# A change to a kernel

A Trainium2 kernel in Tile for eight cores. Each change is traced through the code before it is run; then its result is given, and at the end why.

## The inputs

From the reference program:

~~~python
D_MODEL = 1024
BATCH = 1
SEQ = 512
DEPTH = 1
D_PLE = 256
N_ATTN_HEADS = 8
HEAD_DIM = 64
D_ATTN = N_ATTN_HEADS * HEAD_DIM
N_GMLP_GROUPS = 8
GMLP_GROUP_DIM = 64
D_GMLP = N_GMLP_GROUPS * GMLP_GROUP_DIM
D_MIX = D_ATTN + D_GMLP
D_IN_PROJ = 3 * D_ATTN + 2 * D_GMLP
D_FF = 4 * D_MODEL
MOBA_BLOCK = 256
MOBA_TOPK = 3
Q_CHUNK = 128
GMLP_CHUNK = 128
ROPE_THETA = 500000.0
ROPE_DIM = HEAD_DIM // 4
NORM_EPS = 1e-6
NEG_INF = -1e30
kernel_name = "hymba_moba_gmlp_hybrid_layer"
_drawn_inputs = setup_float32
def setup_float32(seed: int = 0) -> dict:
    key = jax.random.key(0)
    ks = jax.random.split(key, 20)
    f32 = jnp.float32
    def nrm(k, shape, scale):
        return jax.random.normal(k, shape, f32) * scale
    def gain(k, shape):
        return 1.0 + 0.05 * jax.random.normal(k, shape, f32)
    return {
        "x": jax.random.normal(ks[0], (BATCH, SEQ, D_MODEL), f32),
        "p": jax.random.normal(ks[1], (DEPTH, BATCH, SEQ, D_PLE), f32),
        "mix_pre_g": gain(ks[2], (DEPTH, D_MODEL)),
        "w_in": nrm(ks[3], (DEPTH, D_MODEL, D_IN_PROJ), D_MODEL ** -0.5),
        "gmlp_ln_g": gain(ks[4], (DEPTH, D_GMLP)),
        "gmlp_ln_b": nrm(ks[5], (DEPTH, D_GMLP), 0.02),
        "w_s": nrm(ks[6], (DEPTH, N_GMLP_GROUPS, GMLP_CHUNK, GMLP_CHUNK), GMLP_CHUNK ** -0.5),
        "b_s": 1.0 + 0.1 * jax.random.normal(ks[7], (DEPTH, N_GMLP_GROUPS, GMLP_CHUNK), f32),
        "attn_out_g": gain(ks[8], (DEPTH, D_ATTN)),
        "gmlp_out_g": gain(ks[9], (DEPTH, D_GMLP)),
        "w_o": nrm(ks[10], (DEPTH, D_MIX, D_MODEL), D_MIX ** -0.5),
        "mix_post_g": gain(ks[11], (DEPTH, D_MODEL)),
        "mlp_pre_g": gain(ks[12], (DEPTH, D_MODEL)),
        "w_up": nrm(ks[13], (DEPTH, D_MODEL, D_FF), D_MODEL ** -0.5),
        "w_down": nrm(ks[14], (DEPTH, D_FF, D_MODEL), D_FF ** -0.5),
        "mlp_post_g": gain(ks[15], (DEPTH, D_MODEL)),
        "w_ple": nrm(ks[16], (DEPTH, D_PLE, D_MODEL), D_PLE ** -0.5),
        "w_ple_gate": nrm(ks[17], (DEPTH, D_MODEL, D_MODEL), D_MODEL ** -0.5),
        "b_ple_gate": nrm(ks[18], (DEPTH, D_MODEL), 0.02),
        "ple_post_g": gain(ks[19], (DEPTH, D_MODEL)),
    }
def setup_float32(seed=0):
    import zlib
    import numpy as np
    out = dict(_drawn_inputs(seed))
    spreads = {}
    factors = {}
    for name, (base, spread) in spreads.items():
        noise = np.random.default_rng([zlib.crc32(name.encode()), seed]).standard_normal(out[name].shape)
        drawn = base * np.exp(spread * noise) if base else spread * noise
        out[name] = __import__('jax').numpy.asarray(drawn.astype(out[name].dtype))
    for name, factor in factors.items():
        out[name] = (out[name] * factor).astype(out[name].dtype)
    return out
def setup_inputs():
    return {k: jnp.asarray(v).astype(jnp.bfloat16) for k, v in setup_float32(0).items()}
~~~

## The kernel

This version passes the check below.

~~~python
from contextlib import ExitStack
import numpy as np
import ml_dtypes
from concourse import mybir
import concourse.bass as bass
from concourse.masks import make_identity
F32 = mybir.dt.float32
BF = mybir.dt.bfloat16
AF = mybir.ActivationFunctionType
ALU = mybir.AluOpType
AX = mybir.AxisListType
W8 = ("core_a", "core_b", "hbm")
G8 = [list(range(8))]
EPS = 1e-6
NEG = -1e30
def input_shard_spec():
    return {
        "gmlp_ln_g": (None, W8),
        "gmlp_ln_b": (None, W8),
        "w_s": (None, W8, None, None),
        "b_s": (None, W8, None),
        "w_up": (None, None, W8),
        "w_down": (None, W8, None),
    }
def _tables():
    pos = np.arange(512, dtype=np.float32)
    half = 8
    inv = np.float32(500000.0) ** (-np.arange(half, dtype=np.float32) / np.float32(half))
    ang = pos[:, None] * inv[None, :].astype(np.float32)
    cos, sin = np.cos(ang), np.sin(ang)
    c16 = np.concatenate([cos, cos], 1).reshape(4, 128, 16).transpose(1, 0, 2)
    s16 = np.concatenate([-sin, sin], 1).reshape(4, 128, 16).transpose(1, 0, 2)
    i = np.arange(128)
    quad = (i[:, None] % 32 == i[None, :] % 32).astype(np.float32)
    f32 = np.concatenate([c16.reshape(128, 64), s16.reshape(128, 64)], 1).astype(np.float32)
    cmask = np.where(i[None, :] <= i[:, None], 0.0, NEG).astype(np.float32)
    tril_t = (i[:, None] <= i[None, :]).astype(np.float32)
    sel = np.zeros((128, 2, 32), np.float32)
    for r in range(8):
        for k in range(16):
            for m in range(2):
                sel[r * 16 + k, m, m * 16 + k] = 1
    ind = np.zeros((128, 2), np.float32)
    ind[:64, 0] = 1
    ind[64:, 1] = 1
    ones = np.zeros((128, 64), np.float32)
    ones[0] = 1
    qind = np.zeros((128, 128), np.float32)
    for q in range(4):
        qind[q, q * 32:(q + 1) * 32] = 1
    b16 = np.concatenate([cmask, tril_t, sel.reshape(128, 64), ones, ind, qind, quad], 1).astype(ml_dtypes.bfloat16)
    return f32, b16
def kernel(tc, ins, outs):
    nc = tc.nc
    out = outs[0]
    V, S, P, T, SP = nc.vector, nc.scalar, nc.gpsimd, nc.tensor, nc.sync
    f32np, b16np = _tables()
    f32d = nc.inline_tensor(f32np, name="tab_f32")
    b16d = nc.inline_tensor(b16np, name="tab_b16")
    E = mybir.EngineType
    with tc.sbuf_pool(name="sb", bufs=1) as sb, tc.psum_pool(name="ps", bufs=1) as psp:
        def st(shape, dt, name, bufs=1):
            return sb.tile(shape, dt, name=name, bufs=bufs)
        def pa(shape=(128, 512), dt=F32):
            return psp.tile(list(shape), dt, name="pa", tag="pa", bufs=4)
        def pt(shape, dt=BF):
            return psp.tile(list(shape), dt, name="pt", tag="pt", bufs=2)
        def pm(shape, dt=F32):
            return psp.tile(list(shape), dt, name="pm", tag="pm", bufs=1)
        def po(shape, dt=F32):
            return psp.tile(list(shape), dt, name="po", tag="po", bufs=1)
        xs = [st([128, 1024], BF, f"x{c}") for c in range(4)]
        win = st([128, 8, 5, 64], BF, "win")
        ident_t = st([128, 128], BF, "ident")
        cb = st([128, 514], BF, "cb")
        cf = st([128, 128], F32, "cf")
        quad_t = st([128, 128], BF, "quad")
        gx = st([128, 8], BF, "gx")
        gst = st([24, 128], BF, "gst")
        ws = st([128, 128], BF, "ws")
        lng = st([128, 64], BF, "lng")
        lnb = st([128, 64], BF, "lnb")
        bsr = st([1, 128], BF, "bsr")
        G4 = st([4, 2, 256], BF, "G4")
        grow = [st([128, 256], F32 if j == 0 else BF, f"grow{j}") for j in range(4)]
        xmy = [st([128, 256], BF, f"xmy{i}") for i in range(2)]
        psb = st([64, 256], BF, "psb")
        wo = st([128, 8, 1024], BF, "wo")
        wup = st([128, 8, 512], BF, "wup")
        wdn = st([128, 4, 1024], BF, "wdn")
        wple = st([128, 2, 1024], BF, "wple")
        wgt = st([128, 8, 1024], BF, "wgt")
        def load_x(eng, c):
            eng.dma_start(out=xs[c][:], in_=ins["x"][0, c * 128:(c + 1) * 128, :])
        make_identity(nc, ident_t[:])
        load_x(SP, 0)
        load_x(S, 1)
        S.dma_start(out=gx[:], in_=ins["mix_pre_g"][0].rearrange("(p k) -> p k", k=8))
        S.preload_act_table(AF.Gelu)
        pid_s = SP.partition_id()
        w5 = ins["w_in"][0].rearrange("(p kt) (b h d) -> p (kt b) h d", p=128, b=5, h=8)
        for a, b in ((0, 3), (3, 5), (5, 7), (7, 8)):
            SP.dma_start(out=win[:, a:b].rearrange("p k b d -> p (k b) d"),
                         in_=w5[:, a * 5:b * 5, bass.ds(pid_s, 1), :].rearrange("p b o d -> p b (o d)"))
        SP.dma_start(out=cf[:], in_=f32d[:])
        load_x(SP, 2)
        SP.dma_start(out=cb[:], in_=b16d[:, 0:514])
        SP.dma_start(out=ws[:], in_=ins["w_s"][0, 0])
        load_x(SP, 3)
        SP.dma_start(out=lnb[:], in_=ins["gmlp_ln_b"][0:1, :].broadcast_to([128, 64]))
        SP.dma_start(out=bsr[:], in_=ins["b_s"][0, 0:1, :])
        SP.dma_start(out=lng[:], in_=ins["gmlp_ln_g"][0:1, :].broadcast_to([128, 64]))
        def load_misc():
            P.dma_start(out=gst[8:16, 0:64], in_=ins["attn_out_g"][0].rearrange("(k p) -> k p", p=64))
            P.dma_start(out=gst[8:16, 64:128], in_=ins["gmlp_out_g"][0].rearrange("(k p) -> k p", p=64))
            P.dma_start(out=gst[16:24, :], in_=ins["mlp_post_g"][0].rearrange("(k p) -> k p", p=128))
            P.dma_start(out=gst[0:8, :], in_=ins["mlp_pre_g"][0].rearrange("(k p) -> k p", p=128))
            P.dma_start(out=G4[:, 0, :], in_=ins["mix_post_g"][0].rearrange("(q f) -> q f", q=4))
        def load_g4():
            SP.dma_start(out=G4[:, 1, :], in_=ins["b_ple_gate"][0].rearrange("(q f) -> q f", q=4))
        def load_row(j):
            nm_ = ("mix_post_g", "mlp_post_g", "ple_post_g", "b_ple_gate")[j]
            SP.dma_start(out=grow[j][:], in_=ins[nm_][0:1].rearrange("o (q f) -> q o f", q=4).broadcast_to([4, 32, 256]))
        wov = ins["w_o"][0].rearrange("(b r d) n -> b d r n", b=2, d=64)
        def load_wo(b, r):
            SP.dma_start(out=wo[b * 64:(b + 1) * 64, r:r + 2, :], in_=wov[b, :, r:r + 2, :])
        def load_wo1(b, r):
            V.memset(wo[b * 64:(b + 1) * 64, r:r + 2, 0:1], 0.0)
            load_wo(b, r)
        def load_xr(i):
            SP.dma_start(out=xmy[i][:], in_=ins["x"][0, bass.ds(pid_s * 32 + i * 256, 32), :].rearrange("r (q f) -> q r f", q=4))
        wupv = ins["w_up"][0].rearrange("(k p) n -> p k n", p=128)
        wdnv = ins["w_down"][0].rearrange("(k p) n -> p k n", p=128)
        wgtv = ins["w_ple_gate"][0].rearrange("(k p) n -> p k n", p=128)
        def load_wup(k):
            if k < 2:
                V.memset(wup[:, k:k + 2, 0:1], 0.0)
            SP.dma_start(out=wup[:, k:k + 2, :], in_=wupv[:, k:k + 2, :])
        def load_wdn(f):
            V.memset(wdn[:, f, 0:1], 0.0)
            SP.dma_start(out=wdn[:, f, :], in_=wdnv[:, f, :])
        def load_quad():
            SP.dma_start(out=quad_t[:], in_=b16d[:, 514:642])
        def load_psb():
            SP.dma_start(out=psb[:], in_=ins["p"][0, 0].rearrange("(i r) f -> i r f", i=2)[:, bass.ds(pid_s * 32, 32), :])
        def load_ple():
            SP.dma_start(out=wple[:], in_=ins["w_ple"][0].rearrange("(k p) n -> p k n", p=128))
        def load_wgt(k):
            if k not in (2, 5):
                V.memset(wgt[:, k, 0:1], 0.0)
            SP.dma_start(out=wgt[:, k, :], in_=wgtv[:, k, :])
        wz = st([128, 512], BF, "wz")
        V.memset(wz[:], 0.5)
        ident = ident_t[:]
        cmask = cb[:, 0:128]
        trilt = cb[:, 128:256]
        sel = cb[:, 256:320].rearrange("p (m c) -> p m c", m=2)
        ones1 = cb[0:1, 320:384]
        ind = cb[:, 384:386]
        qind = cb[0:4, 386:514]
        C16 = cf[:, 0:64].rearrange("p (c o d) -> p c o d", c=4, o=1)
        S16 = cf[:, 64:128].rearrange("p (c o d) -> p c o d", c=4, o=1)
        quad = quad_t[:]
        nhalf = st([128, 4], F32, "nhalf")
        V.memset(nhalf[:], -0.5)
        epst = st([128, 1], F32, "epst")
        P.memset(epst[:], EPS)
        H = range(2)
        st_src = [st([128, 2, 6], F32, f"st_src{i}") for i in H]
        st_all = [st([128, 8, 2, 6], F32, f"st_all{i}") for i in H]
        mixT = [st([128, 256], BF, f"mixT{i}") for i in H]
        mixA = [st([128, 8, 32], BF, f"mixA{i}") for i in H]
        hTm = {(i, g): st([128, 4, 32], BF, f"hTm{i}{g}") for i in H for g in (0, 1)}
        hTk = {(i, g): ((0, 2), (2, 4)) if g == 0 else ((0, 4),) for i in H for g in (0, 1)}
        hTa = {(i, g, a): st([128, 8, b - a, 32], BF, f"hTa{i}{g}{a}") for (i, g), ks in hTk.items() for a, b in ks}
        part = [st([128, 1024], BF, f"part{m}") for m in range(4)]
        pall = [st([128, 1024], BF, f"pall{m}") for m in range(4)]
        ob = [st([128, 256], BF, f"ob{i}") for i in H]
        oall = [st([128, 8, 256], BF, f"oall{i}") for i in H]
        opieces = {i: tuple((q * 32, q * 32 + 32) for q in range(4)) for i in H}
        xbufs = [[t[:] for t in st_all + mixA + [t for (i, g, a), t in hTa.items() if i == 0]],
              [t[:] for (i, g, a), t in hTa.items() if i == 1] + [t[:] for t in pall[0:3]] + [pall[3][:, 0:512], pall[3][:, 512:1024]],
              [oall[i][a:b] for i in H for a, b in opieces[i]]]
        with tc.manual_schedule(engines={E.PE, E.DVE, E.Activation, E.SP, E.Pool}), ExitStack() as stack, nc.allow_low_precision(reason="the quarter sums feed a bf16 matmul; each is summed in float32 and rounded once"):
            coll = {}
            def exchange(bufs):
                stack.close()
                coll["cc"] = stack.enter_context(tc.collective(replica_groups=G8, shared_outs=bufs, sems=len(bufs)))
                coll["sems"] = iter(coll["cc"].sems)
            class cc:
                @staticmethod
                def wait_inc(*a, **k):
                    return coll["cc"].wait_inc(*a, **k)
            exchange(xbufs[0])
            def bcast(dst, src, **kw):
                sm = next(coll["sems"])
                inc = coll["cc"].remote_dma_broadcast_einops(dst, src, remote_sem=sm, **kw)
                return sm, inc
            def warm(n, wp=None):
                if wp is None:
                    wp = pa()[:]
                for _ in range(n):
                    T.matmul(wp, lhsT=wz[:, 0:wp.shape[0]], rhs=wz[:, 0:wp.shape[1]], start=True, stop=True)
            def v2(name, w=1, dt=F32):
                return [st([128, w], dt, f"{name}{i}") for i in H]
            ssx = v2("ssx", 2)
            ms = v2("ms", 2)
            rx = v2("rx", 2)
            A = [st([128, 2, 320], BF, f"A{i}") for i in H]
            qkT = [st([64, 2, 256], BF, f"qkT{i}") for i in H]
            uT = [st([128, 256], BF, f"uT{i}") for i in H]
            xT = [st([128, 8, 128], BF, f"xT{c}") for c in range(4)]
            gT = st([128, 24], F32, "gT")
            gTb = st([128, 8, 32], BF, "gTb")
            pj = {}
            tpx = {}
            def x_sq(c, eng):
                jk = st([128, 1024], BF, "jk", bufs=2)
                acc = ssx[c // 2][:, c % 2:c % 2 + 1]
                if eng is S:
                    S.activation(jk[:], xs[c][:], AF.Square, accum_out=acc)
                else:
                    eng.scalar_tensor_tensor(jk[:], xs[c][:], 1.0, xs[c][:], ALU.mult, ALU.mult, accum_out=acc)
            def x_tr(c):
                if c >= 2:
                    t = pa([128, 8, 128], BF)
                    tpx[c] = [t[:, 0:4], t[:, 4:8]]
                else:
                    tpx[c] = [f([128, 4, 128], BF)[:] for f in ((pt, pt), (pa, po))[c]]
                for k in range(8):
                    T.transpose(tpx[c][k // 4][:, k % 4, :], xs[c][:].rearrange("s (p k) -> s k p", k=8)[:, k, :], ident)
            def x_cp(c, a, b):
                if c >= 2:
                    V.tensor_copy(xT[c][:, a:b, :], tpx[c][a // 4])
                    return
                V.tensor_tensor(xT[c][:, a:b, :], tpx[c][a // 4],
                                gx[:, a:b].rearrange("p (k o) -> p k o", o=1).broadcast_to([128, b - a, 128]), ALU.mult)
            gxf = st([128, 8], F32, "gxf")
            win2 = st([128, 8, 320], BF, "win2")
            def fold(k):
                (V if k < 6 else P).tensor_scalar(win2[:, k, :], win[:, k].rearrange("p b d -> p (b d)"), gxf[:, k:k + 1], None, ALU.mult)
            def x_r(i):
                V.tensor_scalar(ms[i][:], ssx[i][:], 1.0 / 1024, EPS, ALU.mult, ALU.add)
                P.tensor_tensor(rx[i][:], ms[i][:], nhalf[:, 0:2], ALU.pow)
            def x_r1(c):
                i, j = c // 2, slice(c % 2, c % 2 + 1)
                V.tensor_scalar(ms[i][:, j], ssx[i][:, j], 1.0 / 1024, EPS, ALU.mult, ALU.add)
                P.tensor_tensor(rx[i][:, j], ms[i][:, j], nhalf[:, 0:1], ALU.pow)
            def proj(ks, cs):
                for k in ks:
                    for c in cs:
                        T.matmul(pj[c][:], lhsT=xT[c][:, k, :], rhs=win[:, k].rearrange("p b d -> p (b d)") if c < 2 else win2[:, k, :],
                                 start=(k == 0), stop=(k == 7))
            def evac(c):
                i, j = c // 2, slice(c % 2, c % 2 + 1)
                if i == 1:
                    S.activation(A[i][:, c % 2, 0:192], pj[c][:, 0:192], AF.Copy, scale=rx[i][:, j])
                    return
                V.tensor_scalar(A[i][:, c % 2, 0:128], pj[c][:, 0:128], rx[i][:, j], None, ALU.mult)
            def evac_v(c):
                S.activation(A[c // 2][:, c % 2, 128:192], pj[c][:, 128:192], AF.Copy, scale=rx[c // 2][:, c % 2:c % 2 + 1])
            def gelu(c):
                S.activation(A[c // 2][:, c % 2, 192:320], pj[c][:, 192:320], AF.Gelu, scale=rx[c // 2][:, c % 2:c % 2 + 1])
            rp = {}
            def rope(i):
                qk = A[i][:, :, 0:128].rearrange("p c (b d) -> p c b d", b=2)
                t1 = st([128, 2, 2, 16], F32, "t1", bufs=2)
                t2 = st([128, 2, 2, 16], F32, "t2", bufs=2)
                cs = slice(2 * i, 2 * i + 2)
                V.tensor_tensor(t1[:], qk[:, :, :, 0:16], C16[:, cs].broadcast_to([128, 2, 2, 16]), ALU.mult)
                V.tensor_tensor(t2[:, :, :, 0:8], qk[:, :, :, 8:16], S16[:, cs, :, 0:8].broadcast_to([128, 2, 2, 8]), ALU.mult)
                V.tensor_tensor(t2[:, :, :, 8:16], qk[:, :, :, 0:8], S16[:, cs, :, 8:16].broadcast_to([128, 2, 2, 8]), ALU.mult)
                rp[i] = (qk, t1, t2)
            def rope_b(i):
                qk, t1, t2 = rp[i]
                V.tensor_tensor(qk[:, :, :, 0:16], t1[:], t2[:], ALU.add)
            def stats(i):
                for j in H:
                    V.bn_stats(st_src[i][:, j, :], A[i][:, j, 256:320])
                sm, inc = bcast(st_all[i][:].rearrange("p r c s -> p r (c s)"), st_src[i][:].rearrange("p c s -> p (c s)"),
                                repeat="R p f -> S p R f")
                cc.wait_inc(sm, inc, acquire=[st_all[i][:]])
            qkp = {}
            def qk_tr(i):
                qps = pt([64, 2, 2, 128])
                for j in H:
                    for b in H:
                        T.transpose(qps[:, b, j, :], A[i][:, j, b * 64:(b + 1) * 64], ident)
                qkp[i] = qps
            def qk_cp(i):
                qps = qkp[i]
                if i == 1:
                    S.activation(qkT[i][:, 0, :], qps[:, 0].rearrange("p j d -> p (j d)"), AF.Copy, scale=0.125)
                    S.copy(qkT[i][:, 1, :], qps[:, 1].rearrange("p j d -> p (j d)"))
                    return
                V.tensor_scalar(qkT[i][:, 0, :], qps[:, 0].rearrange("p j d -> p (j d)"), 0.125, None, ALU.mult)
                V.tensor_copy(qkT[i][:, 1, :], qps[:, 1].rearrange("p j d -> p (j d)"))
            for i in H:
                P.memset(uT[i][0:64, :], 1.0)
            utp = {}
            def u_tr(i):
                ups = pt([128, 2, 128])
                for j in H:
                    T.transpose(ups[64:128, j, :], A[i][:, j, 192:256], ident)
                utp[i] = ups
            def u_cp(i):
                S.copy(uT[i][64:128, :], utp[i][64:128].rearrange("p j d -> p (j d)"))
            sps = {}
            def scores(c):
                sp = sps[c] = pa()
                qT = qkT[c // 2][:, 0, (c % 2) * 128:(c % 2 + 1) * 128]
                lo = 0
                if c >= 2:
                    T.matmul(sp[:, 0:256], lhsT=qT, rhs=qkT[0][:, 1, :], start=True, stop=False)
                    lo = 256
                n = (c + 1) * 128
                T.matmul(sp[:, lo:n], lhsT=qT, rhs=qkT[c // 2][:, 1, 0:n - lo], start=(c < 2), stop=False)
                T.matmul(sp[:, c * 128:n], lhsT=ident, rhs=cmask, start=False, stop=True)
            prs = [st([128, 512], BF, f"pr{c}") for c in range(4)]
            pTs = [st([128, 4, 128], BF, f"pT{c}") for c in range(4)]
            nms = [st([128, 1], F32, f"nms{c}") for c in range(4)]
            rss = [st([128, 1], F32, f"rss{c}") for c in range(4)]
            ris = [st([128, 1], F32, f"ris{c}") for c in range(4)]
            def mx(c):
                V.tensor_reduce(nms[c][:], sps[c][:, 0:(c + 1) * 128], AX.X, ALU.max, negate=True)
            def ex(c):
                n = (c + 1) * 128
                S.activation(prs[c][:, 0:n], sps[c][:, 0:n], AF.Exp, bias=nms[c][:, 0:1], accum_out=rss[c][:])
            def psr(c):
                V.reciprocal(ris[c][:], rss[c][:])
            def psc(c):
                n = (c + 1) * 128
                V.tensor_scalar(prs[c][:, 0:n], prs[c][:, 0:n], ris[c][:, 0:1], None, ALU.mult)
            ppp = {}
            def ptr(c):
                pps = pt([128, 4, 128])
                for k in range(c + 1):
                    T.transpose(pps[:, k, :], prs[c][:, k * 128:(k + 1) * 128], ident)
                ppp[c] = pps
            def pcp(c, cp):
                cp(pTs[c][:, 0:c + 1, :], ppp[c][:, 0:c + 1, :])
            psM = {}
            wsT = st([128, 128], BF, "wsT")
            def ws_prep():
                wsT_ps = pt([128, 128])
                T.transpose(wsT_ps[:], ws[:], ident)
                V.tensor_tensor(wsT[:], wsT_ps[:], trilt, ALU.mult)
            def g_bias(i):
                psM[i] = po([128, 256])
                w2 = wsT[:].rearrange("p (o t) -> p o t", o=1).broadcast_to([128, 2, 128])
                b2 = bsr[:].rearrange("p (o t) -> p o t", o=1).broadcast_to([1, 2, 128])
                if i == 0:
                    T.matmul(psM[i][64:128, :], lhsT=lnb[:], rhs=w2, start=True, stop=False)
                T.matmul(psM[i][64:128, :], lhsT=ones1, rhs=b2, start=(i == 1), stop=False)
            def pv(c):
                j = c % 2
                for k in range(c + 1):
                    T.matmul(psM[c // 2][0:64, j * 128:(j + 1) * 128], lhsT=A[k // 2][:, k % 2, 128:192], rhs=pTs[c][:, k, :], start=(k == 0), stop=(k == c))
            mv = [st([128, 2, 2], F32, f"mv{i}") for i in H]
            lv, rl = v2("lv", 2), v2("rl", 2)
            vn = [st([128, 2, 64], BF, f"vn{i}") for i in H]
            vg = [st([128, 2, 64], BF, f"vg{i}") for i in H]
            def aggr(i):
                for j in H:
                    V.bn_aggr(mv[i][:, j, :], st_all[i][:, :, j, :])
            def aggr2(i):
                V.tensor_scalar(lv[i][:], mv[i][:, :, 1], EPS, None, ALU.add)
                P.tensor_tensor(rl[i][:], lv[i][:], nhalf[:, 0:2], ALU.pow)
            def ln_apply(i, js=H):
                for j in js:
                    V.tensor_scalar(vn[i][:, j, :], A[i][:, j, 256:320], mv[i][:, j, 0:1], rl[i][:, j:j + 1], ALU.subtract, ALU.mult)
            def ln_gain(i):
                V.tensor_tensor(vg[i][:], vn[i][:], lng[:].rearrange("p (o d) -> p o d", o=1).broadcast_to([128, 2, 64]), ALU.mult)
                if i == 1:
                    V.tensor_tensor(vg[i][:], vg[i][:], lnb[:].rearrange("p (o d) -> p o d", o=1).broadcast_to([128, 2, 64]), ALU.add)
            def g_mm(i):
                for j in H:
                    T.matmul(psM[i][64:128, j * 128:(j + 1) * 128], lhsT=vg[i][:, j, :], rhs=wsT[:], start=False, stop=(j == 1))
            def mix_out(i):
                V.tensor_tensor(mixT[i][:], psM[i][:], uT[i][:], ALU.mult)
                sm, inc = bcast(mixA[i][:], mixT[i][:].rearrange("p (s f) -> p s f", s=8), rearrange="R p S f -> S p R f")
                cc.wait_inc(sm, inc, acquire=[mixA[i][:]])
            def gains():
                gT_ps2 = pt([128, 24])
                T.transpose(gT_ps2[:], gst[:], ident[0:24, 0:24])
                S.copy(gT[:], gT_ps2[:])
                P.tensor_copy(gTb[:], gT[:, 8:16].rearrange("p (r o) -> p r o", o=1).broadcast_to([128, 8, 32]))
            def rows0():
                gp = pt([128, 256], F32)
                T.matmul(gp[:], lhsT=qind, rhs=G4[:, 0, :], start=True, stop=True)
                S.copy(grow[0][:], gp[:])
            mixG = [st([128, 8, 32], BF, f"mixG{i}") for i in H]
            sq = [st([128, 8, 32], BF, f"sq{i}") for i in H]
            mrag, rag = v2("mrag", 2), v2("rag", 2)
            ragc = st([128, 1], F32, "ragc")
            psA, psB = {}, {}
            o1, o, og, h1 = v2("o1_", 256), v2("o_", 256), v2("og_", 256), v2("h1_", 256)
            ogb = [st([128, 256], BF, "ogb")]
            rd = st([128, 128], BF, "rd")
            h1b = st([128, 256], BF, "h1b")
            h1T = [st([128, 4, 32], BF, f"h1T{j}") for j in H]
            ss1, m1, r1 = v2("ss1_", 1, BF), v2("m1_"), v2("r1_")
            ss2 = st([128, 2], BF, "ss2")
            t2_, e2 = [st([128, 2], F32, n) for n in ("tt2", "e2")]
            jq = st([128, 256], BF, "jq")
            jv = st([128, 256], BF, "jv")
            def quad_sum(ss, n=1, alloc=pm):
                pp = alloc([128, n], F32)
                T.matmul(pp[:], lhsT=quad, rhs=ss, start=True, stop=True)
                return pp
            htp = {}
            def wo_a(i):
                if i == 0:
                    V.tensor_tensor(sq[i][:], mixA[i][:], mixA[i][:], ALU.mult)
                else:
                    S.activation(sq[i][:], mixA[i][:], AF.Square)
                V.tensor_tensor(mixG[i][:], mixA[i][:], gTb[:], ALU.mult)
            rpp = {}
            def wo_stat(i):
                rps = rpp[i] = pm([128, 2])
                for r in range(8):
                    for q in range(4):
                        T.matmul(rps[q * 32:(q + 1) * 32, :], lhsT=sq[i][:, r, :], rhs=ind, start=(r == 0), stop=(r == 7))
            def wo_rag(i):
                V.tensor_scalar(mrag[i][:], rpp[i][:], 1.0 / 512, EPS, ALU.mult, ALU.add)
                P.tensor_tensor(rag[i][:], mrag[i][:], nhalf[:, 0:2], ALU.pow)
            def wo_mm(i, rs=range(8)):
                if 0 in rs:
                    psA[i], psB[i] = pa([128, 256]), pa([128, 256])
                for r in rs:
                    for q in range(4):
                        for b, ps in ((0, psA[i]), (1, psB[i])):
                            T.matmul(ps[q * 32:(q + 1) * 32, :], lhsT=mixG[i][b * 64:(b + 1) * 64, r, :],
                                     rhs=wo[b * 64:(b + 1) * 64, r, q * 256:(q + 1) * 256], start=(r == 0), stop=(r == 7))
            def wo_b(i):
                if i == 0:
                    S.copy(ragc[:], rag[i][:, 0:1])
                S.activation(o1[i][:], psA[i][:], AF.Copy, scale=rag[i][:, 0:1])
                V.scalar_tensor_tensor(o[i][:], psB[i][:], rag[i][:, 1:2], o1[i][:], ALU.mult, ALU.add)
                if i == 0:
                    ple_tr()
                    ple_cp()
                V.scalar_tensor_tensor(jv[:], o[i][:], 1.0, o[i][:], ALU.mult, ALU.mult, accum_out=ss1[i][:])
                P.tensor_tensor((ogb if i == 0 else og)[i][:], o[i][:], grow[0][:], ALU.mult)
            def wo_c(i):
                pp = quad_sum(ss1[i][:])
                if i == 1:
                    S.activation(m1[i][:], pp[:], AF.Ln, scale=1.0 / 1024, bias=epst[:, 0:1])
                    S.activation(r1[i][:], m1[i][:], AF.Exp, scale=-0.5)
                    return
                V.tensor_scalar(m1[i][:], pp[:], 1.0 / 1024, EPS, ALU.mult, ALU.add)
                P.tensor_tensor(r1[i][:], m1[i][:], nhalf[:, 0:1], ALU.pow)
            def wo_x():
                hp = pa([128, 2, 4, 32])
                htp[0] = [hp[:, j] for j in H]
            def wo_d1(i):
                if i == 1:
                    V.scalar_tensor_tensor(h1b[:], og[i][:], r1[i][:, 0:1], xmy[i][:], ALU.mult, ALU.add)
                    htp[i] = [pt([128, 4, 32])[:] for j in H]
                    for j in H:
                        T.transpose(htp[i][j].rearrange("p q i -> p (q i)"), h1b[:, j * 128:(j + 1) * 128], ident)
                    return
                V.tensor_scalar(rd[:], ident, r1[i][:, 0:1], None, ALU.mult)
                P.tensor_tensor(og[i][:], o[i][:], grow[0][:], ALU.mult)
                for j in H:
                    hp = htp[i][j].rearrange("p q i -> p (q i)")
                    c = slice(j * 128, (j + 1) * 128)
                    T.matmul(hp, lhsT=xmy[i][:, c], rhs=ident, start=True, stop=False)
                    T.matmul(hp, lhsT=ogb[i][:, c], rhs=rd[:], start=False, stop=True)
            def wo_d2(i):
                hps = htp[i]
                if i == 1:
                    S.copy(h1T[1][:], hps[1])
                for g in H:
                    sent = []
                    for a, b in hTk[i, g]:
                        V.tensor_tensor(hTm[i, g][:, a:b], hps[g][:, a:b],
                                        gT[:, 0:8].rearrange("p (q j o) -> p j q o", j=2, o=1)[:, g, a:b].broadcast_to([128, b - a, 32]), ALU.mult)
                        sent.append(bcast(hTa[i, g, a][:].rearrange("p r k i -> p r (k i)"), hTm[i, g][:, a:b].rearrange("p k i -> p (k i)"), repeat="R p f -> S p R f"))
                    for (a, b), (sm, inc) in zip(hTk[i, g], sent):
                        cc.wait_inc(sm, inc, acquire=[hTa[i, g, a][:]])
                if i == 1:
                    S.copy(h1T[0][:], hps[0])
            def h1_a(i):
                V.scalar_tensor_tensor(h1[i][:], og[i][:], r1[i][:, 0:1], xmy[i][:], ALU.mult, ALU.add)
                V.scalar_tensor_tensor(jv[:], h1[i][:], 1.0, h1[i][:], ALU.mult, ALU.mult, accum_out=ss2[:, i:i + 1])
            def h1_b():
                pp = quad_sum(ss2[:], 2)
                V.tensor_scalar(t2_[:], pp[:], 1.0 / 1024, EPS, ALU.mult, ALU.add)
                V.scalar_tensor_tensor(e2[:], t2_[:], EPS, t2_[:], ALU.mult, ALU.mult)
            ple = v2("ple_", 256)
            pTt = st([128, 2, 64], BF, "pTt")
            ffT = st([128, 4, 4, 8, 16], BF, "ffT")
            plt = {}
            def ple_tr():
                ppt = pt([128, 2, 64])
                for k in range(2):
                    T.transpose(ppt[:, k, :], psb[:, k * 128:(k + 1) * 128], ident[0:64, 0:64])
                plt[2] = ppt
            def ple_cp():
                V.tensor_copy(pTt[:], plt[2][:])
            def ple_proj(i):
                plp = pa([128, 256])
                for k in range(2):
                    for q in range(4):
                        T.matmul(plp[q * 32:(q + 1) * 32, :], lhsT=pTt[:, k, i * 32:(i + 1) * 32], rhs=wple[:, k, q * 256:(q + 1) * 256],
                                 start=(k == 0), stop=(k == 1))
                plt[i] = plp
            def ple_ev(i):
                S.activation(ple[i][:], plt[i][:], AF.Copy, scale=0.5)
            upp = {}
            def up_mm(i, f, gs=(0, 1), ks=range(4)):
                if 0 in gs and 0 in ks:
                    upp[(i, f)] = pa([128, 256])
                ups = upp[(i, f)]
                for g in gs:
                    for k in ks:
                        a = max(a for a, _ in hTk[i, g] if a <= k)
                        T.matmul(ups[:], lhsT=wup[:, k * 2 + g, f * 128:(f + 1) * 128], rhs=hTa[i, g, a][:, :, k - a, :],
                                 start=(g == 0 and k == 0), stop=(g == 1 and k == 3))
            def up_ev(i, f):
                ups = upp[(i, f)]
                rl1 = st([128, 256], F32, "relu", bufs=2)
                S.activation(rl1[:], ups[:], AF.Relu)
                rv = rl1[:].rearrange("p (r m k) -> p m r k", r=8, m=2)
                V.tensor_tensor(ffT[:, f, i * 2:i * 2 + 2], rv, rv, ALU.mult)
            def up(i, f):
                up_mm(i, f)
                up_ev(i, f)
            dnp = {}
            def dn_mm(m, h, a=0, b=512, fs=range(4)):
                if 0 in fs:
                    dnp[(m, h, a)] = pa([128, b - a])
                dn = dnp[(m, h, a)]
                for f in fs:
                    T.matmul(dn[:], lhsT=ffT[:, f, m].rearrange("p r k -> p (r k)"),
                             rhs=wdn[:, f, h * 512 + a:h * 512 + b], start=(f == 0), stop=(f == 3))
            def dn_ev(m, h, a=0, b=512, cp=None):
                (cp or (V.tensor_copy if h == 0 else S.copy))(part[m][:, h * 512 + a:h * 512 + b], dnp[(m, h, a)][:])
            def down(m, h):
                dn_mm(m, h)
                dn_ev(m, h)
            def send(m, a=0, b=1024):
                sm, inc = bcast(pall[m][:, a:b], part[m][:, a:b], rearrange="R (S i) f -> S (R i) f")
                cc.wait_inc(sm, inc, acquire=[pall[m][:, a:b]])
            yps, zps, yTp, zcp = {}, {}, {}, {}
            yg, h2, th, t4, tg = v2("yg_", 256), v2("h2_", 256), v2("th_", 256), v2("t4_", 256), v2("tg_", 256)
            zh, zc = v2("zh_", 256), v2("zc_", 256)
            yT = [st([128, 8, 32], BF, f"yT{i}") for i in H]
            ss3, m3, s3, ss4, m4, r4 = v2("ss3_", 1, BF), v2("m3_"), v2("s3_"), v2("ss4_", 2, BF), v2("m4_"), v2("r4_")
            def gate_mm(zp, lT, first, ks=range(8)):
                for k in ks:
                    for q in range(4):
                        T.matmul(zp[q * 32:(q + 1) * 32, :], lhsT=lT[:, k, :], rhs=wgt[:, k, q * 256:(q + 1) * 256],
                                 start=(first and k == 0), stop=(k == 7))
            def z_h(i):
                zp = pa([128, 256])
                for j in (1, 0):
                    for k in range(4):
                        for q in range(4):
                            T.matmul(zp[q * 32:(q + 1) * 32, :], lhsT=h1T[j][:, k, :], rhs=wgt[:, k * 2 + j, q * 256:(q + 1) * 256],
                                     start=(j == 1 and k == 0), stop=(j == 0 and k == 3))
                V.tensor_tensor(zh[i][:], zp[:], grow[3][:], ALU.add)
            def y_tr(i, mm, g):
                if mm == 0:
                    yTp[(i, g)] = (po, pm)[g]([128, 4, 32])
                for k in range(4):
                    T.matmul(yTp[(i, g)][:, k, mm * 16:(mm + 1) * 16], lhsT=pall[i * 2 + mm][:, (g * 4 + k) * 128:(g * 4 + k + 1) * 128],
                             rhs=sel[:, mm, mm * 16:(mm + 1) * 16], start=True, stop=True)
            def y_row(i, mm):
                if mm == 0:
                    yps[i] = pt([128, 256], F32)
                for q in range(4):
                    T.matmul(yps[i][q * 32:(q + 1) * 32, :], lhsT=sel[:, mm, :], rhs=pall[i * 2 + mm][:, q * 256:(q + 1) * 256],
                             start=(mm == 0), stop=(mm == 1))
            def y_ev(i, g):
                V.tensor_tensor(yT[i][:, g * 4:g * 4 + 4], yTp[(i, g)][:],
                                gT[:, 16 + g * 4:20 + g * 4].rearrange("p (k o) -> p k o", o=1).broadcast_to([128, 4, 32]), ALU.mult)
            def y_gate(i, ks=range(8)):
                if 0 in ks:
                    zcp[i] = pa([128, 256])
                gate_mm(zcp[i], yT[i], True, ks)
            def y_sq(i):
                S.activation(jq[:], yps[i][:], AF.Square, accum_out=ss3[i][:])
            ypp = {}
            def y_norm1(i):
                ypp[i] = quad_sum(ss3[i][:], 1, pa)
            def y_norm1b(i):
                V.tensor_scalar(m3[i][:], ypp[i][:], 1.0 / 1024, e2[:, i:i + 1], ALU.mult, ALU.add)
                P.tensor_tensor(s3[i][:], m3[i][:], nhalf[:, 0:1], ALU.pow)
            def y_norm2(i):
                V.tensor_tensor(yg[i][:], yps[i][:], grow[1][:], ALU.mult)
            def y_h2(i):
                V.scalar_tensor_tensor(h2[i][:], yg[i][:], s3[i][:, 0:1], h1[i][:], ALU.mult, ALU.add)
            def y_norm(i):
                y_norm1(i)
                y_norm1b(i)
                y_norm2(i)
            h2b = st([128, 256], BF, "h2b")
            h2T = st([128, 8, 32], BF, "h2T")
            def h2_a():
                V.scalar_tensor_tensor(h2b[:], yg[0][:], s3[0][:, 0:1], h1[0][:], ALU.mult, ALU.add)
            def h2_b1():
                hps = pt([128, 2, 4, 32])
                for j in range(2):
                    T.transpose(hps[:, j].rearrange("p q i -> p (q i)"), h2b[:, j * 128:(j + 1) * 128], ident)
                htp[2] = hps
            def h2_b2():
                hps = htp[2]
                V.tensor_copy(h2T[:].rearrange("p (q j) i -> p q j i", j=2), hps[:].rearrange("p j q i -> p q j i"))
            def h2_c():
                V.scalar_tensor_tensor(h2[0][:], yg[0][:], s3[0][:, 0:1], h1[0][:], ALU.mult, ALU.add)
            def gate0(h):
                zp = zcp[0, h] = pa([128, 128])
                T.matmul(zp[:], lhsT=qind, rhs=G4[:, 1, h * 128:(h + 1) * 128], start=True, stop=False)
                for k in range(8):
                    for q in range(4):
                        T.matmul(zp[q * 32:(q + 1) * 32, :], lhsT=h2T[:, k, :],
                                 rhs=wgt[:, k, q * 256 + h * 128:q * 256 + (h + 1) * 128], start=False, stop=(k == 7))
            def p_sig1a(i, h):
                c = slice(h * 128, (h + 1) * 128)
                V.scalar_tensor_tensor(zc[i][:, c], zcp[i][:, c], s3[i][:, 0:1], zh[i][:, c], ALU.mult, ALU.add)
            def p_sig1(i, h):
                c = slice(h * 128, (h + 1) * 128)
                S.activation(th[i][:, c], zcp[i, h][:] if i == 0 else zc[i][:, c], AF.Tanh, scale=0.5)
                V.scalar_tensor_tensor(t4[i][:, c], th[i][:, c], 1.0, ple[i][:, c], ALU.add, ALU.mult)
            def p_sig3(i, h):
                c = slice(h * 128, (h + 1) * 128)
                V.scalar_tensor_tensor(jv[:, c], t4[i][:, c], 1.0, t4[i][:, c], ALU.mult, ALU.mult, accum_out=ss4[i][:, h:h + 1])
            def p_sig2(i):
                V.tensor_tensor(tg[i][:], t4[i][:], grow[2][:], ALU.mult)
            fpp = {}
            gate = st([128, 1], BF, "gate")
            def p_fin1(i, h):
                if h == 0:
                    fpp[i] = pt([128, 1], F32)
                pp = fpp[i]
                T.matmul(pp[:], lhsT=quad, rhs=ss4[i][:, h:h + 1], start=(h == 0), stop=(h == 1))
            def p_r(i):
                pp = fpp[i]
                if i == 0:
                    V.tensor_scalar(m4[i][:], pp[:], 1.0 / 1024, EPS, ALU.mult, ALU.add)
                    P.tensor_tensor(r4[i][:], m4[i][:], nhalf[:, 0:1], ALU.pow)
                else:
                    S.activation(m4[i][:], pp[:], AF.Ln, scale=1.0 / 1024, bias=epst[:, 0:1])
                    S.activation(r4[i][:], m4[i][:], AF.Exp, scale=-0.5)
            def store(i, q, eng):
                ov = out[0].rearrange("(i R r) (q f) -> i q r R f", R=8, i=2, q=4)
                eng.dma_start(out=ov[i, q], in_=oall[i][q * 32:(q + 1) * 32])
            def p_fin2(i):
                V.scalar_tensor_tensor(ob[i][:], tg[i][:], r4[i][:, 0:1], h2[i][:], ALU.mult, ALU.add)
                sent = []
                for a, b in opieces[i]:
                    sent.append(bcast(oall[i][a:b], ob[i][a:b], repeat="R p f -> S p R f"))
                if i == 1:
                    S.copy(gate[:], ob[1][:, 0:1])
                    store(0, 3, S)
                for (a, b), (sm, inc) in zip(opieces[i], sent):
                    cc.wait_inc(sm, inc, acquire=[oall[i][a:b]])
                    q = a // 32
                    if i == 1 or q < 3:
                        store(i, q, SP if q % 2 == 0 or i == 0 else S)
            pj[0], pj[1] = pa([128, 320]), pa([128, 320])
            wq = pm([128, 512])
            warm(5, wq[:])
            load_misc()
            x_sq(0, S)
            x_tr(0)
            x_sq(1, S)
            x_cp(0, 0, 4)
            x_cp(0, 4, 8)
            x_r(0)
            x_tr(1)
            proj(range(3), [0])
            x_cp(1, 0, 4)
            x_cp(1, 4, 8)
            V.tensor_copy(gxf[:], gx[:])
            for k in range(8):
                fold(k)
            proj(range(3), [1])
            for ks in ((3, 4), (5, 6), (7,)):
                proj(ks, [0])
                proj(ks, [1])
            warm(2, wq[:])
            load_wo1(0, 0)
            evac(0)
            evac(1)
            gelu(0)
            gelu(1)
            evac_v(0)
            evac_v(1)
            S.preload_act_table_set("natural_log_exp_and_others")
            x_tr(2)
            rope(0)
            load_wo1(1, 0)
            rope_b(0)
            load_wo1(0, 2)
            stats(0)
            load_wo1(1, 2)
            ws_prep()
            qk_tr(0)
            u_tr(0)
            u_cp(0)
            qk_cp(0)
            load_wo1(0, 4)
            warm(1, wq[:])
            scores(0)
            scores(1)
            x_cp(2, 0, 4)
            aggr(0)
            mx(0)
            load_wo1(1, 4)
            aggr2(0)
            ex(0)
            mx(1)
            load_wo1(0, 6)
            ex(1)
            pj[2], pj[3] = pa([128, 320]), pa([128, 320])
            gains()
            rows0()
            x_tr(3)
            g_bias(0)
            x_sq(2, S)
            x_sq(3, S)
            psr(0)
            psc(0)
            ptr(0)
            ln_apply(0, (0,))
            psr(1)
            psc(1)
            ln_apply(0, (1,))
            proj(range(1), [2])
            pcp(0, V.tensor_copy)
            ln_gain(0)
            ptr(1)
            proj(range(1, 2), [2])
            pcp(1, V.tensor_copy)
            S.preload_act_table(AF.Gelu)
            pv(0)
            g_mm(0)
            proj(range(2, 3), [2])
            pv(1)
            x_cp(2, 4, 8)
            x_r1(2)
            load_wo1(1, 6)
            mix_out(0)
            load_wup(0)
            load_psb()
            load_quad()
            load_ple()
            load_xr(0)
            load_wup(2)
            load_xr(1)
            proj(range(3, 5), [2])
            x_r1(3)
            x_cp(3, 0, 4)
            x_cp(3, 4, 8)
            proj(range(5, 8), [2])
            proj(range(4), [3])
            evac(2)
            gelu(2)
            wo_a(0)
            load_wup(4)
            load_wup(6)
            wo_stat(0)
            wo_rag(0)
            wo_mm(0)
            proj(range(4, 8), [3])
            wo_b(0)
            evac(3)
            gelu(3)
            S.preload_act_table_set("natural_log_exp_and_others")
            rope(1)
            g_bias(1)
            warm(2)
            wo_c(0)
            ple_proj(0)
            rope_b(1)
            stats(1)
            qk_tr(1)
            u_tr(1)
            qk_cp(1)
            u_cp(1)
            wo_x()
            wo_d1(0)
            ple_proj(1)
            wo_d2(0)
            load_wdn(0)
            load_wdn(1)
            ple_ev(0)
            ple_ev(1)
            scores(2)
            scores(3)
            mx(2)
            load_wdn(2)
            ex(2)
            aggr(1)
            mx(3)
            load_wdn(3)
            ex(3)
            aggr2(1)
            up_mm(0, 0, (0,), (0, 1))
            up_mm(0, 1, (0,), (0, 1))
            up_mm(0, 0, (0,), (2, 3))
            up_mm(0, 1, (0,), (2, 3))
            psr(2)
            psc(2)
            psr(3)
            psc(3)
            load_wgt(0)
            up_mm(0, 0, (1,))
            ptr(2)
            up_mm(0, 1, (1,))
            pcp(2, S.copy)
            ptr(3)
            ln_apply(1)
            pcp(3, S.copy)
            ln_gain(1)
            up_ev(0, 0)
            up_mm(0, 2, (0,))
            pv(2)
            pv(3)
            g_mm(1)
            up_mm(0, 2, (1,))
            mix_out(1)
            load_wgt(1)
            load_g4()
            load_wgt(2)
            up_ev(0, 1)
            up_ev(0, 2)
            load_wgt(3)
            up_mm(0, 3)
            dn_mm(0, 0, fs=(0, 1))
            wo_a(1)
            load_wgt(4)
            load_wgt(5)
            wo_mm(1, (0, 1))
            wo_stat(1)
            wo_rag(1)
            up_ev(0, 3)
            load_wgt(6)
            load_wgt(7)
            load_row(3)
            wo_mm(1, range(2, 8))
            wo_b(1)
            load_row(1)
            load_row(2)
            dn_mm(0, 0, fs=(2, 3))
            dn_ev(0, 0, cp=S.copy)
            dn_mm(0, 1)
            dn_mm(1, 0, fs=(0,))
            wo_c(1)
            dn_ev(0, 1, cp=S.copy)
            dn_mm(1, 0, fs=(1, 2, 3))
            dn_mm(1, 1, fs=(0, 1))
            wo_d1(1)
            exchange(xbufs[1])
            wo_d2(1)
            send(0)
            dn_ev(1, 0)
            dn_mm(1, 1, fs=(2, 3))
            dn_ev(1, 1)
            send(1)
            h1_a(0)
            h1_a(1)
            z_h(1)
            up_mm(1, 0, (0,), (0, 1))
            up_mm(1, 1, (0,), (0, 1))
            up_mm(1, 0, (0,), (2, 3))
            up_mm(1, 1, (0,), (2, 3))
            up_mm(1, 0, (1,))
            up_ev(1, 0)
            up_mm(1, 1, (1,))
            up_ev(1, 1)
            up_mm(1, 2)
            h1_b()
            up_ev(1, 2)
            up(1, 3)
            y_row(0, 0)
            y_row(0, 1)
            y_sq(0)
            down(2, 0)
            y_norm(0)
            down(2, 1)
            S.preload_act_table(AF.Tanh)
            send(2)
            h2_a()
            dn_mm(3, 0)
            h2_b1()
            dn_ev(3, 0)
            h2_b2()
            send(3, 0, 512)
            dn_mm(3, 1, 0, 256)
            dn_mm(3, 1, 256, 512)
            dn_ev(3, 1, 0, 256, V.tensor_copy)
            dn_ev(3, 1, 256, 512, S.copy)
            send(3, 512, 1024)
            exchange(xbufs[2])
            h2_c()
            gate0(0)
            p_sig1(0, 0)
            p_sig3(0, 0)
            gate0(1)
            p_sig1(0, 1)
            p_sig3(0, 1)
            y_tr(1, 0, 0)
            y_tr(1, 0, 1)
            y_row(1, 0)
            y_tr(1, 1, 0)
            y_ev(1, 0)
            y_row(1, 1)
            y_sq(1)
            p_fin1(0, 0)
            y_tr(1, 1, 1)
            y_ev(1, 1)
            p_fin1(0, 1)
            y_gate(1, range(2))
            p_r(0)
            p_sig2(0)
            y_norm1(1)
            y_norm1b(1)
            y_norm2(1)
            y_gate(1, range(2, 8))
            p_fin2(0)
            p_sig1a(1, 0)
            p_sig1a(1, 1)
            p_sig1(1, 0)
            p_sig1(1, 1)
            S.preload_act_table_set("natural_log_exp_and_others")
            p_sig3(1, 0)
            p_fin1(1, 0)
            p_sig3(1, 1)
            p_fin1(1, 1)
            y_h2(1)
            p_sig2(1)
            p_r(1)
            p_fin2(1)
~~~

## The check

Each version is built for the chip and then run in the instruction-level simulator with its race detector on. The run must end, and the outputs must be finite and agree with the reference within bounds. A version can fail by a data race, a semaphore race, a deadlock, NaN or inf, wrong values, a read of memory that it has not written, or a refusal by the build. The simulator fills memory that was never written with NaN and refuses most reads of bytes that still belong to an earlier tile. Tile gives a tile its slot at its first write; tiles of one tag take their slots in the order in which the code first writes them, while other ready work may be reordered; a deadlock over slots is found when the kernel is built. The race detector takes semaphore waits and drains, with what follows from them, as order. Queue order serves between TensorE's matmuls and transposes, except in the row-tile case below; on another engine it does not order a compute instruction's write after an earlier compute instruction's read, whatever the distance. It also counts as data races, when nothing orders them, two engines on one PSUM bank and 32-partition quadrant, reads included; two matmuls from different row tiles of one tiling mode into one bank and quadrant; and two Pool instructions in which different Q7 cores both read or both write the same 16 partitions, the cores being counted from each operand's start partition. A wait on an engine's compute instruction covers its earlier compute instructions. Most reads of SBUF or PSUM bytes last written under another tensor's name are refused, padding included.

## Change 1, to the kernel above

~~~diff
--- before.py
+++ after.py
@@ -451,8 +451,7 @@
                 V.tensor_scalar(m1[i][:], pp[:], 1.0 / 1024, EPS, ALU.mult, ALU.add)
                 P.tensor_tensor(r1[i][:], m1[i][:], nhalf[:, 0:1], ALU.pow)
             def wo_x():
-                hp = pa([128, 2, 4, 32])
-                htp[0] = [hp[:, j] for j in H]
+                htp[0] = [f([128, 4, 32])[:] for f in (pa, po)]
             def wo_d1(i):
                 if i == 1:
                     V.scalar_tensor_tensor(h1b[:], og[i][:], r1[i][:, 0:1], xmy[i][:], ALU.mult, ALU.add)
@@ -462,11 +461,11 @@
                     return
                 V.tensor_scalar(rd[:], ident, r1[i][:, 0:1], None, ALU.mult)
                 P.tensor_tensor(og[i][:], o[i][:], grow[0][:], ALU.mult)
+                hps = [hp.rearrange("p q i -> p (q i)") for hp in htp[i]]
                 for j in H:
-                    hp = htp[i][j].rearrange("p q i -> p (q i)")
-                    c = slice(j * 128, (j + 1) * 128)
-                    T.matmul(hp, lhsT=xmy[i][:, c], rhs=ident, start=True, stop=False)
-                    T.matmul(hp, lhsT=ogb[i][:, c], rhs=rd[:], start=False, stop=True)
+                    T.matmul(hps[j], lhsT=xmy[i][:, j * 128:(j + 1) * 128], rhs=ident, start=True, stop=False)
+                for j in H:
+                    T.matmul(hps[j], lhsT=ogb[i][:, j * 128:(j + 1) * 128], rhs=rd[:], start=False, stop=True)
             def wo_d2(i):
                 hps = htp[i]
                 if i == 1:
@@ -750,7 +749,6 @@
             load_ple()
             load_xr(0)
             load_wup(2)
-            load_xr(1)
             proj(range(3, 5), [2])
             x_r1(3)
             x_cp(3, 0, 4)
@@ -797,6 +795,7 @@
             aggr(1)
             mx(3)
             load_wdn(3)
+            load_xr(1)
             ex(3)
             aggr2(1)
             up_mm(0, 0, (0,), (0, 1))
~~~

### Trace

1. Hunks in order.
 - `wo_x`: one `pa([128, 2, 4, 32])` tile (1 KiB per partition) becomes two [128, 4, 32] F32 tiles, one from tag `pa` (bufs=4) and one from tag `po` (bufs=1). `htp[0]` stays a list of two APs.
 - `wo_d1(0)`: the two groups' matmuls change order to xmy j=0, xmy j=1, ogb j=0, ogb j=1. The AP rearrangement is hoisted into `hps`.
 - `load_xr(1)` leaves its place after `load_wup(2)` and goes after `load_wdn(3)`; buffer `xmy1`, SP queue.

2. Shapes and operands. Each tile takes 512 bytes per partition, inside one 2 KiB bank. `hp.rearrange("p q i -> p (q i)")` gives [128, 128], matching lhsT [128, 128] and rhs `ident` or `rd` [128, 128]. In `wo_d2(0)`, `hps[g][:, a:b]` still indexes a [128, 4, 32] AP. Legal.

3. Do the interleaved groups clear each other? The Trainium skill's PSUM page says that a second `first_mm` in a bank and quadrant clears the first group's bits, so its next accumulation overwrites. The new order is start(0), start(1), add(0), add(1). In one shared bank this would lose the xmy part of j=0. Here `f in (pa, po)` gives two tiles, and PSUM tiles are padded to a bank, so the two starts hit different banks. The bits survive. Closed by the two tags.

4. `load_xr(1)` later: who reads `xmy[1]`? The readers are `wo_d1(1)` (`xmy[i][:]` in `scalar_tensor_tensor`) and `h1_a(1)`. Both follow `wo_b(1)`, well after `load_wdn(3)`. `wo_d1(0)` reads `xmy[0]`, still loaded after `load_ple()`. The write precedes its readers in code, so the RAW dependency is tracked. `pid_s` was set at the start. Closed.

5. Tag `pa`: one allocation before and one after, at the same point in the order. Its reader `wo_d2(0)` is unchanged. The count in that tag is unchanged, so the later `scores(2)`, `scores(3)` and `up_mm` allocations see the same sequence.

6. Tag `po`, bufs=1. Which tiles take it, by first write?
 - `x_tr(1)`: second half, read by `x_cp(1, 4, 8)`.
 - `g_bias(0)`: `psM[0]`, last read by `mix_out(0)`.
 - `g_bias(1)`: `psM[1]`, first written by `T.matmul(psM[i][64:128, :], lhsT=ones1, rhs=b2, start=(i == 1), stop=False)`.
 - New: `htp[0][1]`, first written in `wo_d1(0)`.
 - Later: `y_tr(1, 0, 0)`.

7. Is `psM[1]` free when `wo_d1(0)` writes? The code order is `rope(1)`, `g_bias(1)`, `warm(2)`, `wo_c(0)`, ..., `u_cp(1)`, `wo_x()`, `wo_d1(0)`. So `psM[1]` takes the only slot before `wo_d1(0)`. Its remaining accesses are `pv(2)`, `pv(3)`, `g_mm(1)` on PE and `V.tensor_tensor(mixT[i][:], psM[i][:], uT[i][:], ALU.mult)` in `mix_out(1)`. All come after `wo_d1(0)`. The slot is therefore still held.

8. Can PE go past it? The body runs under `tc.manual_schedule(engines={E.PE, E.DVE, ...})`, which lists PE and DVE. If their code order is kept, PE meets `T.matmul(hps[1], lhsT=xmy[0]..., start=True)` before `scores(2)`, `ptr(2)`, `pv(2)` and `g_mm(1)`. The matmul waits for the release of `psM[1]`; that release waits for `mix_out(1)`, which needs `pv(2)`, `pv(3)` and `g_mm(1)`, all behind the waiting matmul on PE.

9. Could reordering rescue it? Suppose PE work could move ahead. `mix_out(1)` needs `g_mm(1)`, which needs `vg[1]` from `ln_apply(1)`, and `pv(2)` from `ex(2)`; none of these data depends on `wo_d1(0)`. Thus the cycle rests on engine order. On DVE, `wo_d2(0)` reads both `hps[g]`, including the `po` tile, and comes before `mx(2)` and `mix_out(1)`; with DVE order held there is a second cycle. The argument of `manual_schedule` names the engines, and the hand-interleaved code order only has meaning if kept. Allocation in first-write order also puts `psM[1]` ahead of the new tile, so the new tile cannot take the slot first.

10. Remaining: `wo_x()` itself writes nothing, so moving the tile call does not move the slot request; it falls at the j=1 xmy matmul. No other place changes.

11. Weighing. Steps 2 to 5 close. Steps 6 to 9 leave a certain cycle on the single `po` slot: the new tile waits for `psM[1]`, whose completion sits behind the new tile's matmul. No data reaches comparison. The forecast is a deadlock over slots, found when the kernel is built.

Verdict before the run: it deadlocks (chance of passing: 3 in 100).

### Result

The version deadlocked.

~~~text
concourse.bass_interp.DeadlockException: Deadlock detected!
Tile po_691 (needed by I-695, InstMatmult from kernel.py::466) is waiting for a slot of tag 'po' (without tag= or offset=, a tile's tag is its name) of pool 'ps' (bufs=1); all of that tag's slots are held by po_656.
If the tiles on a line above must be live at the same time, raise bufs= for their tag or give some of them another tag.
Core 0, ins I-696, InstMatmult from kernel.py::468 deadlocked waiting for instruction I-695, InstMatmult from kernel.py::466 to start in instruction I-696
Core 0, ins I-697, InstMatmult from kernel.py::468 deadlocked waiting for instruction I-696, InstMatmult from kernel.py::468 to start in instruction I-697
Core 0, ins I-697, InstMatmult from kernel.py::468 deadlocked waiting for instruction I-695, InstMatmult from kernel.py::466 to start in instruction I-697
Core 0, ins I-699, InstMatmult from kernel.py::505 deadlocked waiting for instruction I-697, InstMatmult from kernel.py::468 to start in instruction I-699
Core 0, ins I-700, InstMatmult from kernel.py::505 deadlocked waiting for instruction I-699, InstMatmult from kernel.py::505 to start in instruction I-700
Core 0, ins I-701, InstMatmult from kernel.py::505 deadlocked waiting for instruction I-699, InstMatmult from kernel.py::505 to start in instruction I-701
Core 0, ins I-702, InstMatmult from kernel.py::505 deadlocked waiting for instruction I-701, InstMatmult from kernels/tile_own_9
~~~

## Trying a fix

Steps 6 to 8 found it: `po_691` is `htp[0][1]`, requested by the j=1 xmy matmul I-695 at line 466. `po_656` is `psM[1]`, which keeps the one slot until `mix_out(1)`. I-696 and I-697 queue behind I-695. The message's last line is cut.

~~~diff
--- before.py
+++ after.py
@@ -452,5 +452,5 @@
                 P.tensor_tensor(r1[i][:], m1[i][:], nhalf[:, 0:1], ALU.pow)
             def wo_x():
-                htp[0] = [f([128, 4, 32])[:] for f in (pa, po)]
+                htp[0] = [f([128, 4, 32])[:] for f in (pa, pm)]
             def wo_d1(i):
                 if i == 1:
~~~

The slot of `pm` is held by the quad sum of `wo_c(0)`, whose one reader, the `m1[0]` scaling on DVE, precedes `wo_d1(0)`. The next `pm` tile is `wo_stat(1)`, after `wo_d2(0)` has read both halves, so no cycle forms. The halves keep separate banks, and the `pa` count stays that of the passing kernel. The remaining risk is the moved `load_xr(1)`, whose readers all come later; it looks small. Chance of passing: 93 in 100.

The patched version passed the check.

The run confirms that with the second half of `htp[0]` in `pm` the whole version passes; it was not run on a chip. The patch cures the fault and keeps both banks, the split loops and the later `load_xr(1)`. The j=1 xmy matmul must wait until `wo_c(0)`'s sum has been read. In the passing kernel it stood behind that read too, since it followed the j=0 `ogb` matmul, which needs `rd`; now it no longer waits for `rd`. No run tested the `load_xr(1)` hunk alone. No other printed place needs mending.

## Why change 1 failed

A tag with bufs=1 has one slot, held until its tile's last access; that access must not be, or depend on, an instruction that in an engine's kept order stands behind one that waits for a later tile of the tag. The rule follows from bufs=1 in `po` and from the message. Before the change both halves of `htp[0]` shared one tile of `pa`, with four slots, so `wo_d1(0)` asked for nothing that `psM[1]` held.

On a chip. The build stops while the instructions are being ordered, so no program exists and nothing reaches a chip.

The trace in hindsight. The forecast was right; steps 6 to 8 decided it and hold. One detail of step 9 is false: `vg[1]` is written by `ln_gain(1)`, from the `vn[1]` that `ln_apply(1)` writes. Neither depends on `wo_d1(0)`, so the argument stands. The doubt left open there, whether `manual_schedule` keeps PE order, is settled by the message's chain of matmuls that wait for earlier ones to start. The second cycle named in step 9, through DVE order, does not appear in the printed part of the message. The patched version passed with the later `load_xr(1)` in place, in line with step 4.

To carry over. When a tile moves to a tag with bufs=1 under a manual schedule, find the tile holding that slot at the new first write and check that its last access neither is nor depends on an instruction that comes later on the writing engine, or later on another engine than a use of the new tile.
